# A change to a kernel

A Trainium2 kernel in raw Bass. Each change is traced through the code before it is run; then its result is given, and at the end why.

## The inputs

From the reference program:

~~~python
D_MODEL = 1024
BATCH = 1
SEQ = 1024
DEPTH = 1
DEC_BATCH = 8
DEC_SEQ = 1
PAST_LEN = 512
PAGE_SIZE = 128
HEAD_DIM = 64
DIL_GROUPS = ((128, 1), (512, 4), (2048, 16))
HEADS_PER_GROUP = 4
N_ATTN_HEADS = HEADS_PER_GROUP * len(DIL_GROUPS)
ATTN_W = N_ATTN_HEADS * HEAD_DIM
ATTN_OUT_W = HEADS_PER_GROUP * HEAD_DIM
STRIDE_STEPS = 128
CHUNK = 128
SG_GROUPS = 4
SG_GROUP_W = 128
SG_W = SG_GROUPS * SG_GROUP_W
D_FF = -(-8 * D_MODEL // (3 * 256)) * 256
IN_W = 3 * ATTN_W + 2 * SG_W + 2 * D_MODEL
EPS = 1e-6
SCALE = HEAD_DIM ** -0.5
NEG = -1e30
kernel_name = 'gated_dilated_attn_gmlp_decoder_step'
_drawn_inputs = setup_inputs
def setup_inputs(seed: int = 0) -> dict:
    key = jax.random.key(seed)
    ks = jax.random.split(key, 24)
    f32 = jnp.float32
    def nrm(k, shape, scale):
        return jax.random.normal(k, shape, f32) * scale
    def gain(k, shape):
        return 1.0 + 0.05 * jax.random.normal(k, shape, f32)
    cache_len = [min(w, PAST_LEN) for (w, _) in DIL_GROUPS]
    return {
        'x_prompt': nrm(ks[0], (BATCH, SEQ, D_MODEL), 1.0),
        'x_sample': nrm(ks[1], (DEC_BATCH, DEC_SEQ, D_MODEL), 1.0),
        'cache_win0': nrm(ks[2], (DEPTH, DEC_BATCH, cache_len[0], 2, HEADS_PER_GROUP, HEAD_DIM), 1.0),
        'cache_win1': nrm(ks[3], (DEPTH, DEC_BATCH, cache_len[1], 2, HEADS_PER_GROUP, HEAD_DIM), 1.0),
        'cache_win2': nrm(ks[4], (DEPTH, DEC_BATCH, cache_len[2], 2, HEADS_PER_GROUP, HEAD_DIM), 1.0),
        'g_mix_pre': gain(ks[5], (DEPTH, D_MODEL)),
        'g_mix_post': gain(ks[6], (DEPTH, D_MODEL)),
        'g_ffn_pre': gain(ks[7], (DEPTH, D_MODEL)),
        'g_ffn_post': gain(ks[8], (DEPTH, D_MODEL)),
        'w_in': nrm(ks[9], (DEPTH, D_MODEL, IN_W), D_MODEL ** -0.5),
        'ln_v_g': gain(ks[10], (DEPTH, SG_W)),
        'ln_v_b': nrm(ks[11], (DEPTH, SG_W), 0.02),
        'w_sg': nrm(ks[12], (DEPTH, SG_GROUPS, CHUNK, CHUNK), 0.5 * CHUNK ** -0.5),
        'b_sg': 1.0 + nrm(ks[13], (DEPTH, SG_GROUPS, CHUNK), 0.1),
        'w_proj_attn': nrm(ks[14], (DEPTH, ATTN_OUT_W, D_MODEL), ATTN_OUT_W ** -0.5),
        'w_proj_sg': nrm(ks[15], (DEPTH, SG_W, D_MODEL), SG_W ** -0.5),
        'w_out': nrm(ks[16], (DEPTH, D_MODEL, D_MODEL), D_MODEL ** -0.5),
        'w_gate': nrm(ks[17], (DEPTH, D_MODEL, D_FF), D_MODEL ** -0.5),
        'w_up': nrm(ks[18], (DEPTH, D_MODEL, D_FF), D_MODEL ** -0.5),
        'w_down': nrm(ks[19], (DEPTH, D_FF, D_MODEL), D_FF ** -0.5),
    }
def setup_inputs(seed=0):
    import zlib
    import numpy as np
    out = dict(_drawn_inputs(seed))
    spreads = {}
    factors = {'ln_v_b': 2.759}
    for name, (base, spread) in spreads.items():
        noise = np.random.default_rng([zlib.crc32(name.encode()), seed]).standard_normal(out[name].shape)
        drawn = base * np.exp(spread * noise) if base else spread * noise
        out[name] = __import__('jax').numpy.asarray(drawn.astype(out[name].dtype))
    for name, factor in factors.items():
        out[name] = (out[name] * factor).astype(out[name].dtype)
    return out
~~~

## The kernel

This version passes the check below. Parts that the changes do not touch are left out, as marked.

~~~python
from contextlib import ExitStack
import concourse.bass as bass
from concourse import mybir
ALU = mybir.AluOpType
ACT = mybir.ActivationFunctionType
F32 = mybir.dt.float32
F32R = mybir.dt.float32r
BF16 = mybir.dt.bfloat16
I32 = mybir.dt.int32
P = 128
D = 1024
KD = D // P
SEQ = 1024
NS = 8
NT = SEQ + NS
TG = NT // 3
HD = 64
SLOTS = 4
GROUPS = 3
# ... lines 20 to 31 left out
STAGES = [("uv", 8, 8), ("qkv0", 9, 9), ("pb", 4, 8), ("gb0", 4, 4), ("qkv1", 9, 9), ("gb1", 4, 4),
          ("ga", 8, 8), ("pa", 2, 8), ("wo", 8, 8), ("ffn", 60, 80), ("tail", 6, 12)]
U0, M0 = {}, {}
_u = _m = 0
for _name, _nu, _nm in STAGES:
    U0[_name], M0[_name] = _u, _m
# ... lines 38 to 40 left out
FG = 4
# ... lines 42 to 46 left out
def gates_done(n):
    return [c // KD for c in gate_chunks(n) if c % KD == KD - 1]
# ... lines 49 to 54 left out
    def link(self, ins):
        ins.then_inc(self.sem, 1)
        self.n += 1
        self.eng.wait_ge(self.sem, self.term + self.n)
# ... lines 59 to 63 left out
def build(nc, A, O):
    ctx = ExitStack()
    sem = lambda name: ctx.enter_context(nc.semaphore(name))
    base = (nc.sbuf_base + 31) // 32 * 32
    RB = KD * NT * 4
    R = [base + RB * i for i in range(5)]
    W = base + 5 * RB
    R4 = base + 4 * RB
    X = R4 + RB
    W = nc.sbuf_usable_end // 32 * 32 - 6 * 4096
    XEND = W
    def at(name, shape, dt, off):
        n = 4 if dt in (F32, F32R, I32) else 2
        for s in shape[1:]:
            n *= s
        assert off + n <= nc.sbuf_usable_end, (name, off, n)
        return nc.alloc_sbuf_tensor_at(name, shape, dt, offset=off), off + (n + 31) // 32 * 32
    with ctx:
        w_raw = [at(f"w_raw{i}", [P, 8 * P], F32, W + 4096 * i)[0] for i in range(2)]
        w_hi = [at(f"w_hi{i}", [P, 8 * P], F32R, W + 4096 * (2 + i))[0] for i in range(2)]
        w_lo = [at(f"w_lo{i}", [P, 8 * P], F32R, W + 4096 * (4 + i))[0] for i in range(2)]
        h_hi, _ = at("h_hi", [P, KD, NT], F32R, R[0])
        h_lo, _ = at("h_lo", [P, KD, NT], F32R, R[1])
        xT, _ = at("xT", [P, KD, NT], F32, R[0])
        oa_hi, _o = at("oa_hi", [P, 2, NT], F32R, R[1])
        oa_lo, _o = at("oa_lo", [P, 2, NT], F32R, _o)
        pt, _o = at("pt", [P, 4, TG], F32, _o)
        f_hi, _ = at("f_hi", [P, KD, NT], F32R, R[1])
        mb, _ = at("mb", [P, KD, NT], F32, R[2])
        m_hi, _ = at("m_hi", [P, KD, NT], F32R, R[2])
        f_lo, _ = at("f_lo", [P, KD, NT], F32R, R[2])
        uv, _ = at("uv", [P, 8, NT], F32, R[3])
        ob_hi, _o = at("ob_hi", [P, 4, NT], F32R, R[3])
        ob_lo, _ = at("ob_lo", [P, 4, NT], F32R, _o)
        m_lo, _ = at("m_lo", [P, KD, NT], F32R, R[3])
        y2, _ = at("y2", [P, KD, NT], F32, R[3])
        g_pre, _o = at("g_pre", [P, D], F32, R[2])
        lnvg, _o = at("lnvg", [P, SGW], F32, _o)
        lnvb, _o = at("lnvb", [P, SGW], F32, _o)
        bsg, _o = at("bsg", [P, 4, P], F32, _o)
        wsg, _o = at("wsg", [P, 4, P], F32, _o)
        wsT, _o = at("wsT", [P, 4, P], F32, _o)
        vc, _o = at("vc", [P, 4, P], F32, _o)
        vt, _o = at("vt", [P, SGW], F32, _o)
        mixt, _o = at("mixt", [P, 4, P], F32, _o)
        w00, _o = at("w00", [NS, 8], F32, _o)
        vw, _o = at("vw", [NS, SGW], F32, _o)
        iot, _o = at("iot", [P, 256], I32, _o)
        iom, _o = at("iom", [P, 256], I32, _o)
        gpack, _o = at("gpack", [24, P], F32, _o)
        assert _o <= R[3]
# ... lines 115 to 121 stand in the diff
        assert _o <= R[4]
        cv, _o = at("cv", [P, 24, 256], F32, R[3] + 2 * NT * 4)
        assert _o <= R[4]
# ... lines 125 to 130 stand in the diff
        a_hi, _o = at("a_hi", [P, FG, NT], F32R, R4)
        a_lo, _ = at("a_lo", [P, FG, NT], F32R, _o)
        xin = [at(f"xin{i}", [P, D], F32, R4 + 4096 * i)[0] for i in range(8)]
        xins, _ = at("xins", [P, D], F32, X)
        m_main, _o = at("m_main", [P, 7, P], BF16, VTO)
        m_edge, _o = at("m_edge", [P, 32, 7], BF16, _o)
        m_far, _o = at("m_far", [P, 2, 256], BF16, _o)
        e_now, _o = at("e_now", [P, 32, 4], BF16, _o)
        ident, _o = at("ident", [P, P], F32, _o)
        ones, _o = at("ones", [P, P], F32, _o)
        gains, _o = at("gains", [P, 3, KD], F32, _o)
        sqkv, _o = at("sqkv", [P, 2, 9, NS], F32, _o)
        stat, _o = at("stat", [P, 64], F32, _o)
        assert _o <= XEND, (_o, XEND)
        kraw, _o = at("kraw", [P, 2, 256], F32, X)
        qb, _o = at("qb", [P, 2, 256], F32, _o)
        kq, _o = at("kq", [P, 2, 256], F32, _o)
        qz, _o = at("qz", [P, 2, 3, NS, 2], F32, _o)
        sst, _o = at("sst", [P, 2, 96], F32, _o)
        ssr, _o = at("ssr", [32, 320], F32, _o)
        spT, _o = at("spT", [P, 6, 32], F32, _o)
        smask, _o = at("smask", [32, 3, NS], F32, _o)
        svt, _o = at("svt", [NS, 3, 2, 256], F32, _o)
        assert _o <= VTO, (_o, VTO)
        qtok, _ = at("qtok", [NS, GROUPS, 256], F32, VTO)
        nt_, _o = at("nt_", [P, 3, TG], F32, X)
        sg, _ = at("sg", [P, NT], F32, _o)
        xre = [at(f"xre{i}", [P, D], F32, R[1] + 4096 * i)[0] for i in range(8)]
        xres, _ = at("xres", [P, D], F32, X)
        acc, _o = at("acc", [P, 3, TG], F32, X + 6 * TG * 4)
        diag, _o = at("diag", [P, 3, P], F32, _o)
        sq, _o = at("sq", [P, 2, TG], F32, _o)
        assert _o <= VTO, (_o, VTO)
        diag2, _ = at("diag2", [P, 3, P], F32, VTO)
        r2, _ = at("r2", [P, 3, TG], F32, X + 6 * TG * 4)
        yt, _ = at("yt", [P, 8, D], F32, R4)
        yts, _ = at("yts", [NS, D], F32, X)
# ... lines 168 to 181 left out
        full = [sem(f"bank_full{i}") for i in range(3)]
# ... lines 183 to 191 left out
        ln_u, ln_v, ln_t, ln_var, ln_sd, ln_n, ln_mix, ln_o, ln_hi, ln_lo, ln_w, ln_wt = [sem("ln_" + s) for s in (
            "gelu_u", "gelu_v", "turned", "var", "sd", "normalised", "mixed", "gated", "hi", "lo", "weighted", "wturned")]
        sgv_out = sem("sg_v_stored")
        kv_t, kv_d = sem("kv_turned"), sem("kv_stored")
        kv_c = [sem("kv_copied_act"), sem("kv_copied_dve")]
        at_q, at_s, at_m, at_p, at_t0, at_t1, at_c0, at_c1, at_pv, at_o, at_ot, at_oc, at_g, at_gu = [sem("at_" + s) for s in (
# ... lines 198 to 211 left out
        n_s, n_v, n_sd, n_d, n_b = [[sem(f"norm{i}_{name}") for i in range(3)] for name in ("sum", "var", "sd", "diag", "spread")]
# ... lines 213 to 228 left out
        def _(sp):
# ... lines 230 to 260 left out
            def store_kv(pair):
                sp.wait_ge(kv_c[0], 6 * (pair + 1))
                sp.wait_ge(kv_c[1], 5 * (pair + 1))
                for g, name in enumerate(("kv_prompt_g0", "kv_prompt_g1", "kv_prompt_g2")):
                    for kv in range(2):
                        dst = O[name][0, 0, :, kv, 2 * pair:2 * pair + 2, :].rearrange("s h d -> s (h d)")
                        src = vtok if kv else kst
                        for half in ((0, 1) if g == 2 else (1,)):
                            for r in range(4):
# ... lines 270 to 273 left out
                                if g == 0:
                                    sp.dma_start(dst[r:P:4, :], src[96:128, tile, :]).then_inc(kv_d, 16)
                                else:
                                    first = 512 * half if g == 2 else 0
                                    sp.dma_start(dst[first + r:first + 512:4, :], src[:, tile, :]).then_inc(kv_d, 16)
# ... lines 279 to 286 left out
            for i in range(4):
                u = U0["gb0"] + i
# ... lines 289 to 304 left out
            for i in range(8):
                u = U0["ga"] + i
                load_w(u, u % 2, chunks(w_in, 0, 8, GA_COL + P * i, P), 8)
                if i == 1:
                    sp.wait_ge(at_oc, 17)
                    sp.wait_ge(at_gu, 26)
                    sp.wait_ge(kv_d, 16 * 64)
# ... lines 312 to 317 left out
            for g in range(GROUPS):
# ... lines 319 to 335 left out
            with sp.Fori(0, ROUNDS) as i:
                for j in range(FG):
                    u = U0["ffn"] + 12 * i + 2 * j
                    load_w(u, 0, chunks(wg, 0, 8, 512 * i + P * j, P), 8)
                    load_w(u + 1, 1, chunks(wu, 0, 8, 512 * i + P * j, P), 8)
                for j in range(4):
                    u = U0["ffn"] + 12 * i + 8 + j
# ... lines 343 to 357 left out
            sp.wait_ge(kv_d, 16 * 64)
# ... lines 359 to 361 left out
        def _(pe):
# ... lines 363 to 370 left out
            def job(m, par, b, tg, kc, width, hi, lo, out=None, wait=True, aside=None):
# ... lines 372 to 378 left out
                return ins.then_inc(full[tg], 1)
# ... lines 380 to 389 left out
            def pair(U, M, hi, lo, after_pair, before=None, aside={}):
                for n in range(6):
                    tg, j = n // 2, n % 2
                    if tg == 0:
                        pe.wait_ge(w_lo_s, U + j + 1)
# ... lines 395 to 402 left out
                    job(M + j, (U + j) % 2, 0, tg, 8, P, hi, lo, bank[n % 3], wait=False, aside=aside.get(n))
# ... lines 404 to 441 left out
            def kv_turns(pair):
# ... lines 443 to 446 left out
                for g in range(GROUPS):
# ... lines 448 to 466 left out
                    pe.wait_ge(ws_c, 1)
                for g in range(4):
                    ins = turn(psT[0][0:n, P * g:P * g + P], vc[:, g, 0:n])
                ins.then_inc(ln_t, 1)
            def ln_mixing(c):
                if c == 0:
                    pe.wait_ge(ws_c, 1)
                if c < 8:
                    pe.wait_ge(ln_n, c + 1)
                    if c:
                        pe.wait_ge(ln_o, c)
                    for g in range(4):
                        ins = mm(psA[:, P * g:P * g + P], vt[:, P * g:P * g + P], wsT[:, g, :], start=True, stop=True)
                else:
                    pe.wait_ge(ln_w, 1)
                    pe.wait_ge(ln_o, 8)
                    for g in range(4):
                        ins = turn(psA[:, P * g:P * g + NS], vw[:, P * g:P * g + P])
                ins.then_inc(ln_mix, 1)
            for j in range(9):
                u, m = U0["qkv0"] + j, M0["qkv0"] + j
                def after(b, tg, j=j):
                    if tg == 0:
                        ln_turn(j)
                    if tg == 2:
                        ln_mixing(j)
                unit(u, m, u % 2, 8, h_hi, h_lo, after=after)
            kv_turns(0)
            pe.wait_ge(ln_lo, 9)
            with pe.Fori(0, 2) as i:
# ... lines 497 to 502 stand in the diff
                    pe.wait_ge(at_q, 2 * T + 2)
                    pe.wait_ge(at_m, N + 1)
                    kr = qk[:, 3, 0:SEQ].rearrange("p (c i) -> p c i", c=4)
                    w = P * (hh + 1)
                    mm(psA[:, :].rearrange("p (c i) -> p c i", c=4), qst[:, hh, e, 0, :], kr[:, :, P * hh:P * hh + P],
                       start=True, stop=True)
                    if hh:
                        mm(psC[:, 0:P].rearrange("p (i c) -> p i c", c=4), qst[:, hh, e, 0, :],
                           kr.rearrange("p c i -> p i c")[:, 96:128, :], start=True, stop=True)
                    for g in (1, 2):
                        ins = mm(psB[:, w * (g - 1):w * g], qst[:, hh, e, g, :], qk[:, 3 + g, bass.ds(256 * r, w)],
                                 start=True, stop=True)
                    ins.then_inc(at_s, 1)
                def turns(i, n):
                    N, nb = 16 * pair + 8 * i + n, 9 if n // 2 % 2 else 6
                    pe.wait_ge(at_p, N + 1)
                    pe.wait_ge(at_c0, N + 1)
                    pe.wait_ge(at_c1, N + 1)
                    for b in range(nb):
                        if b == 8:
                            pe.wait_ge(at_o, N + 1)
                            pe.wait_ge(at_oc, 8 * pair + 4 * i + n // 2 + 1)
                        out = psO[:, 256:384] if b == 8 else psT[b // 4][:, P * (b % 4):P * (b % 4) + P]
                        ins = turn(out, pr[:, n % 2, P * b:P * b + P])
                        if b == 3:
                            ins.then_inc(at_t0, 1)
                    ins.then_inc(at_t1, 1)
                def pv(i, n):
                    r, hh, e = 2 * i + n // 4, n // 2 % 2, n % 2
                    N = 16 * pair + 8 * i + n
# ... lines 533 to 550 left out
                def gates(i, n):
                    for c in gate_chunks(n):
                        q, k = c // KD, c % KD
                        if k == 0:
                            if q % 3 == 0:
                                pe.wait_ge(w_lo_s, U + 2 * i + q // 3 + 1)
                            pe.wait_ge(free[q % 3], M + 2 * i + q // 3 + 1)
                            pe.wait_ge(free[(q - 2) % 3], M + 2 * i + (q - 2) // 3 + 2)
                        ins = product3(gbank[q % 2], (U + q // 3) % 2, slice(P * k, P * k + P), h_hi, h_lo, k, q % 3,
                                       k == 0, k == KD - 1)
                        if k == KD - 1:
                            ins.then_inc(full[q % 3], 1)
# ... lines 563 to 580 left out
            attention(0, U0["gb0"], M0["gb0"])
# ... lines 582 to 586 left out
            def sample_step(j, tg):
                if j == 0 and tg == 0:
                    for g in range(GROUPS):
# ... lines 590 to 596 left out
                elif j == 5 and tg == 0:
                    pe.wait_ge(s_nc, 5)
                    pe.wait_ge(s_qz, 1)
                    for g in range(GROUPS):
# ... lines 601 to 604 left out
                elif j == 5 and tg == 1:
# ... lines 606 to 610 left out
                    for g in range(GROUPS):
                        ins = turn(psC[0:32, 288 + 8 * g:296 + 8 * g], sst[0:NS, 1, 32 * g:32 * g + 32])
                    ins.then_inc(s_rows, 1)
                elif j == 6 and tg == 0:
# ... lines 615 to 618 left out
                    for g in range(GROUPS):
                        ins = turn(psA[0:NS, 96 + 32 * g:128 + 32 * g], ssr[:, 288 + 8 * g:296 + 8 * g])
                    ins.then_inc(s_pt, 1)
            def sample_pv(c):
                if c == 0:
                    pe.wait_ge(s_ptc, 3)
                for p in range(2):
                    if c < GROUPS:
# ... lines 627 to 630 left out
                    if c == GROUPS and p == 0:
                        pe.wait_ge(sv_in, 16 * 24)
                    kk = c - GROUPS
# ... lines 634 to 697 left out
            def ffn_round(i):
                first = isinstance(i, int)
                if first:
                    pair(U0["ffn"], M0["ffn"], f_hi, f_lo, True, f_ready, {
                        0: {1: lambda: norm_spread(1, 0)}, 1: {4: lambda: norm_sum(0, 2)},
                        2: {1: lambda: norm_spread(1, 1)}, 4: {1: lambda: norm_spread(1, 2)}})
                for j in range(2 if first else 0, 2 * FG):
                    unit(U0["ffn"] + 12 * i + j, M0["ffn"] + 16 * i + j, j % 2, 8, f_hi, f_lo,
                         before=after_pair(M0["ffn"]) if first and j == 2 else None)
                for j in range(4):
                    unit(U0["ffn"] + 12 * i + 8 + j, M0["ffn"] + 16 * i + 8 + 2 * j, j % 2, 4, a_hi, a_lo,
# ... lines 709 to 758 left out
        def _(act):
# ... lines 760 to 763 left out
            def split(u, par, m_used):
                act.wait_ge(w_in_s[par], 16 * (u // 2 + 1) if isinstance(u, int) else u)
                if m_used is not None:
                    act.wait_ge(full[2], m_used)
                fn(w_hi[par][:], w_raw[par][:], ACT.Copy).then_inc(w_hi_s, 1)
            def split_in(u0, per, i, j, m_used):
                u = u0 + j + 2
                par = u % 2
                if isinstance(i, int):
                    u += per * i
                    if u < UNITS:
                        split(u, par, m_used)
                    return
                act.wait_ge(w_in_s[par], 16 * (u // 2 + 1) + 8 * per * i)
                act.wait_ge(full[2], m_used)
                fn(w_hi[par][:], w_raw[par][:], ACT.Copy).then_inc(w_hi_s, 1)
# ... lines 780 to 790 left out
            def first_copies(tg, js=(0, 1)):
                for j in js:
                    act.wait_ge(full[tg], j + 1)
# ... lines 794 to 815 left out
            split_in(0, 2, 0, 0, 1)
            first_copies(2, [1])
            split_in(0, 2, 0, 1, 2)
# ... lines 819 to 822 left out
            with act.Fori(1, 4) as i:
                for j in range(2):
                    for tg in range(3):
                        act.wait_ge(full[tg], 2 * i + j + 1)
                        fn(uv[:, 2 * i + j, tgc[tg]], bank[tg][:, 0:TG], ACT.Copy).then_inc(free[tg], 1)
                    split_in(0, 2, i, j, 2 * i + j + 1)
            def qkv_copy(pair, j, tg):
                act.wait_ge(full[tg], M0[f"qkv{pair}"] + j + 1)
                src = bank[tg][:, 0:TG]
                n = TG // 4 if tg < 2 else (SEQ - 2 * TG) // 4
                last = []
                if j < 6:
                    out = qk[:, j, 0:SEQ].rearrange("p (r i) -> p r i", r=4)[:, :, TG // 4 * tg:TG // 4 * tg + n]
                    a = fn(out, src[:, 0:4 * n].rearrange("p (i r) -> p r i", r=4), ACT.Copy)
                else:
                    a = fn(vT[:, j - 6, TG * tg:TG * tg + 4 * n], src[:, 0:4 * n], ACT.Copy)
                if tg == 2:
                    a.then_inc(act_s, 1)
                    a = fn(sqkv[:, pair, j, :], src[:, 4 * n:TG], ACT.Copy)
                    act.wait_ge(act_s, 9 * pair + j + 1)
                a.then_inc(free[tg], 1)
            def kv_copy(pair):
                for a in range(0, 11, 2):
                    act.wait_ge(kv_t, 11 * pair + a + 1)
                    n = 1 if a == 6 else 4
                    out = vtok[:, 4 * a:4 * a + n] if a < 7 else kst[:, 4 * (a - 7):4 * (a - 7) + 4]
                    fn(out, by4(psK[a % 4])[:, 0:n], ACT.Copy).then_inc(kv_c[0], 1)
            def gelus(c):
                n = P if c < 8 else NS
                cols = slice(P * c, P * c + n)
                if c:
                    act.wait_ge(ln_t, c)
                fn(vc[:, :, 0:n], uv[:, 4:8, cols], ACT.Gelu_apprx_tanh).then_inc(ln_v, 1)
                fn(uv[:, 0:4, cols], uv[:, 0:4, cols], ACT.Gelu_apprx_tanh).then_inc(ln_u, 1)
            for tg in range(3):
                act.wait_ge(free[tg], M0["qkv0"] + 1)
            gelus(0)
            for j in range(9):
                n = P if j < 8 else NS
                rows = n
                qkv_copy(0, j, 0)
# ... lines 864 to 874 stand in the diff
            with act.Fori(0, 2) as i:
                for j in range(2):
                    for b in range(2):
                        for tg in range(3):
                            m = 4 * i + 2 * j + b
                            act.wait_ge(full[tg], M0["pb"] + m + 1)
                            fn(mb[:, m, tgc[tg]], bank[tg][:, 0:TG], ACT.Copy, scale=0.5).then_inc(free[tg], 1)
                    split_in(U0["pb"], 2, i, j, M0["pb"] + 4 * i + 2 * j + 2)
            def attention(pair, U, M):
                def probs(i, n):
                    N, w = 16 * pair + 8 * i + n, 1152 if n // 2 % 2 else 768
                    act.wait_ge(at_m, N + 2)
                    fn(pr[:, n % 2, 0:w], pr[:, n % 2, 0:w], ACT.Exp, scale=SCALE, bias=stat[:, 48 + n % 2:49 + n % 2],
                       accum_out=stat[:, 50 + n % 2:51 + n % 2]).then_inc(at_p, 1)
                def copy0(i, n):
                    N = 16 * pair + 8 * i + n
                    act.wait_ge(at_t0, N + 1)
                    act.wait_ge(at_pv, N + 1)
                    fn(prT[:, 0:4, :], by4(psT[0]), ACT.Copy).then_inc(at_c0, 1)
                def ocopy(i, t):
                    T = 8 * pair + 4 * i + t
                    act.wait_ge(at_ot, T + 3)
                    out = oaT[:, pair, 0:SEQ].rearrange("p (h i r) -> p h r i", h=2, r=4)
                    fn(out[:, t % 2, bass.ds(2 * i + t // 2, 1), :].rearrange("p o i -> p (o i)"), psO[:, 384:512],
                       ACT.Copy).then_inc(at_oc, 1)
                def gate(i, q):
                    m, G = M + 2 * i + q // 3, 12 * pair + 6 * i + q
                    act.wait_ge(full[q % 3], m + 1)
                    act.wait_ge(at_gu, G + 1)
                    fn(gt[:, q % 2, :], gbank[q % 2][:, 0:TG], ACT.Tanh, scale=0.5).then_inc(free[q % 3], 1)
                    if q % 3 == 2:
                        split_in(U, 2, i, q // 3, m + 1)
                with act.Fori(0, 2) as i:
                    probs(i, 0)
                    gate(i, 0)
                    for n in range(1, 9):
# ... lines 911 to 915 left out
                        for q in gates_done(n):
                            gate(i, q)
                    ocopy(i, 3)
            attention(0, U0["gb0"], M0["gb0"])
            for j in range(9):
                if j == 6:
                    act.wait_ge(kv_d, 16 * 32)
                for tg in range(3):
                    qkv_copy(1, j, tg)
                split_in(U0["qkv1"], 0, 0, j, M0["qkv1"] + j + 1)
            kv_copy(1)
            attention(1, U0["gb1"], M0["gb1"])
            def oa_high(tg):
                act.wait_ge(full[tg], M0["pa"])
                fn(oa_hi[:, :, tgc[tg]], oaT[:, :, tgc[tg]], ACT.Copy).then_inc(oa_h, 1)
            act.wait_ge(kv_d, 16 * 64)
            for j in range(8):
                for tg in range(3):
                    act.wait_ge(full[tg], M0["ga"] + j + 1)
# ... lines 935 to 941 left out
                if j < 7:
                    split_in(U0["ga"], 0, 0, j, M0["ga"] + j + 1)
            act.wait_ge(s_oa, 2)
            oa_high(2)
            split_in(U0["ga"], 0, 0, 7, M0["ga"] + 8)
            for k in range(24):
                act.wait_ge(m_t, k + 1)
                fn(m_hi[:, k // 3, tgc[k % 3]], pt[:, 2 * (k % 2) + 1, :], ACT.Copy).then_inc(m_h, 1)
                if k % 12 == 11:
                    split_in(U0["pa"], 0, 0, k // 12, M0["pa"] + 4 * (k // 12) + 4)
# ... lines 952 to 955 left out
            def y1_copy(j, tg, src):
                act.wait_ge(full[tg], M0["wo"] + j + 1)
                fn(y1[:, j, tgc[tg]], src[:, 0:TG], ACT.Copy).then_inc(free[tg], 1)
            for j in range(WT):
# ... lines 960 to 963 left out
                split_in(U0["wo"], 0, 0, j, M0["wo"] + j + 1)
# ... lines 965 to 973 left out
            def y1_pair(n):
                y1_copy(WT + n % 2, n // 2, bank[n % 3])
            def r2_copy(tg):
                act.wait_ge(n_b[1], tg + 1)
                fn(r2[:, tg, :], psT[1][:, 0:TG], ACT.Copy).then_inc(r2_s, 1)
            def silu(m, tg):
                act.wait_ge(free[tg], m + 2)
                fn(sg[:, tgc[tg]], sg[:, tgc[tg]], ACT.Silu).then_inc(ff_sg, 1)
            def a_high(m, j, tg):
                act.wait_ge(free[tg], m + 2)
                fn(a_hi[:, j, tgc[tg]], sq[:, (3 * j + tg) % 2, :], ACT.Copy).then_inc(ff_h, 1)
            for n in range(3):
                y1_pair(n)
            root(0, 0)
            y1_pair(3)
            squares(0, range(0, 3))
            y1_pair(4)
            split_in(U0["wo"], 0, 0, 6, M0["wo"] + 7)
            squares(0, range(3, 7))
            y1_pair(5)
            split_in(U0["wo"], 0, 0, 7, M0["wo"] + 8)
            squares(0, range(7, 8))
            for tg in range(3):
                if tg < 2:
                    root(0, tg + 1)
                root(1, tg)
                r2_copy(tg)
                m = M0["ffn"]
                if tg < 2:
                    squares(tg + 1, range(0, 3))
# ... lines 1004 to 1011 stand in the diff
                    m = M0["ffn"] + 16 * i + 2 * j
                    for tg in range(3):
                        silu(m, tg)
                    split_in(U0["ffn"], 12, i, 2 * j, m + 1)
                    for tg in range(3):
                        a_high(m + 1, j, tg)
                    split_in(U0["ffn"], 12, i, 2 * j + 1, m + 2)
                for j in range(4):
                    split_in(U0["ffn"], 12, i, 8 + j, M0["ffn"] + 16 * i + 8 + 2 * j + 2)
            ffn_round(0)
            with act.Fori(1, ROUNDS) as i:
                ffn_round(i)
            for j in range(2):
                m = M0["tail"] + 2 * j
                for tg in range(3):
                    silu(m, tg)
                split_in(U0["tail"], 0, 0, 2 * j, m + 1)
                for tg in range(3):
                    a_high(m + 1, j, tg)
                split_in(U0["tail"], 0, 0, 2 * j + 1, m + 2)
            act.wait_ge(ff_l, 3 * KF + 2)
            for k in range(24):
                tg, b = k // 8, k % 8
                act.wait_ge(free[tg], M0["tail"] + 4 + b + 2)
                if k >= 2:
                    act.wait_ge(y2_a, k - 1)
                fn(sq[:, k % 2, :], y2[:, b, tgc[tg]], ACT.Square).then_inc(y2_q, 1)
                if k in (13, 21):
                    root(2, 0 if k == 13 else 1)
            root(2, 2)
# ... lines 1042 to 1047 left out
        def _(dve):
# ... lines 1049 to 1059 left out
            def lo_in(u0, per, i, j):
                par = (u0 + j) % 2
                u = u0 + j + 2 + per * i
                if not isinstance(u, int) or u < UNITS:
                    lo_split(u, par)
# ... lines 1065 to 1095 left out
            with dve.Fori(0, 4) as i:
                for j in range(2):
                    lo_in(0, 2, i, j)
            def kv_copy(pair):
                if pair:
                    dve.wait_ge(kv_d, 16 * 32)
# ... lines 1102 to 1106 left out
            for c in range(9):
# ... lines 1108 to 1134 left out
                v.tensor_tensor(ob_lo[:, :, cols], mixt[:, :, 0:n], ob_hi[:, :, cols].bitcast(F32), ALU.subtract
                                ).then_inc(ln_lo, 1)
                dve.wait_ge(ln_lo, c + 1)
                lo_in(U0["qkv0"], 0, 0, c)
            kv_copy(0)
            with dve.Fori(0, 2) as i:
                for j in range(2):
                    lo_in(U0["pb"], 2, i, j)
            dve.wait_ge(masks_s, 1)
            def attention(pair, U, M):
# ... lines 1145 to 1148 left out
                    w = P * (hh + 1)
                    dve.wait_ge(at_s, N + 4)
                    dve.wait_ge(at_t1, N + 1)
                    if n % 4 == 0:
                        st.link(v.tensor_copy(m_now[:], m_main[:, bass.ds(3 - r, 4), :]))
                        st.link(v.tensor_copy(e_now[:], m_edge[:, :, bass.ds(3 - r, 4)]))
                    v.memset(stat[:, 63:64], 0.0)
                    def add_max(out, in0, in1, accum):
                        return v.tensor_tensor_reduce(out, in0, in1, 1.0, NEG, ALU.add, ALU.max, accum)
                    far = add_max(pr[:, s_, 512:512 + 2 * w].rearrange("p (g i) -> p g i", g=2),
                                  psB[:, 0:2 * w].rearrange("p (g i) -> p g i", g=2), m_far[:, :, 256 - w:256], mx[1])
                    st.mark(far)
                    if hh:
                        st.mark(add_max(pr[:, s_, 1024:1152].rearrange("p (i c) -> p i c", c=4),
                                        psC[:, 0:P].rearrange("p (i c) -> p i c", c=4), e_now[:], mx[2]))
                    st.link(add_max(pr[:, s_, 0:512].rearrange("p (c i) -> p c i", c=4),
                                    psA[:, :].rearrange("p (c i) -> p c i", c=4), m_now[:], mx[0]))
                    if hh:
                        st.link(v.tensor_scalar(mx[0], mx[0], mx[2], None, ALU.max))
                    v.tensor_scalar(stat[:, 48 + s_:49 + s_], mx[0], mx[1], -SCALE, ALU.max, ALU.mult).then_inc(at_m, 1)
                def copy1(i, n):
                    N, hh = 16 * pair + 8 * i + n, n // 2 % 2
                    dve.wait_ge(at_t1, N + 3)
                    dve.wait_ge(at_pv, N + 1)
                    ins = v.tensor_copy(prT[:, 4:8 if hh else 6, :], by4(psT[1])[:, 0:4 if hh else 2])
                    if hh:
                        st.link(ins)
                        ins = v.tensor_copy(prT[:, 8, :], psO[:, 256:384])
                    ins.then_inc(at_c1, 1)
                def gated(i, q):
                    G = 12 * pair + 6 * i + q
# ... lines 1180 to 1187 stand in the diff
                    dve.wait_ge(at_pv, N + 2)
                    dve.wait_ge(at_ot, T + 1)
                    st.link(v.reciprocal(stat[:, 52:53], stat[:, 50 + e:51 + e]))
                    v.tensor_scalar(otok[:, n // 2 % 2, HD * e:HD * e + HD], psO[:, P:P + HD], stat[:, 52:53], None, ALU.mult
                                    ).then_inc(at_o, 1)
                with dve.Fori(0, 2) as i:
                    st.enter(i, 4 * 2 + 4 * 4 + 4 + 4 + 8)
                    maxima(i, 0)
                    gated(i, 0)
                    for n in range(1, 9):
                        copy1(i, n - 1)
                        if n < 8:
                            maxima(i, n)
# ... lines 1201 to 1206 stand in the diff
                lo_in(U0["qkv1"], 0, 0, j)
            kv_copy(1)
            attention(1, U0["gb1"], M0["gb1"])
            dve.wait_ge(kv_d, 16 * 64)
            dve.wait_ge(at_oc, 17)
            st.link(v.memset(qz[:], 0.0))
            for p in range(2):
                for e in range(2):
                    hd = slice(HD * e, HD * e + HD)
                    st.link(v.tensor_copy(qz[hd, p, :, :, e], sqkv[hd, p, 0:3, :]))
            dve.sem_inc(s_qz, 1)
            dve.wait_ge(s_nt, 1)
            for g in range(GROUPS):
                v.tensor_copy(svt[:, g].rearrange("b k c -> b (k c)"), [psA, psB, psC][g][0:NS, :]).then_inc(s_nc, 1)
            v.tensor_copy(qtok[:, 0:2, :].rearrange("b g c -> b (g c)"), psT[0][0:NS, :]).then_inc(s_nc, 1)
            v.tensor_copy(qtok[:, 2, :], psT[1][0:NS, 0:256]).then_inc(s_nc, 1)
            def oa_low(tg):
                dve.wait_ge(oa_h, tg + 1)
                v.tensor_tensor(oa_lo[:, :, tgc[tg]], oaT[:, :, tgc[tg]], oa_hi[:, :, tgc[tg]].bitcast(F32), ALU.subtract
                                ).then_inc(oa_s, 1)
            def k_scores(kk):
                n, g = kk // 3, kk % 3
                ck = CKEYS[g]
                dve.wait_ge(sk_in[kk % 2], 16 * (kk // 2 + 1))
                dve.wait_ge(sq_in[kk % 2], 16 * (kk // 2 + 1))
                if kk >= 2:
                    dve.wait_ge(s_sc, kk - 1)
                v.tensor_tensor(kq[0:ck, kk % 2, :], kraw[0:ck, kk % 2, :], qb[0:ck, kk % 2, :], ALU.mult).then_inc(s_kq, 1)
                dve.wait_ge(s_kq, kk + 1)
                v.tensor_reduce(sst[0:ck, 0, 32 * g + 4 * n:32 * g + 4 * n + 4],
                                kq[0:ck, kk % 2, :].rearrange("p (s d) -> p s d", d=HD), mybir.AxisListType.X, ALU.add
                                ).then_inc(s_sc, 1)
            for j in range(8):
# ... lines 1240 to 1260 left out
                else:
                    lo_in(U0["ga"], 0, 0, j)
# ... lines 1263 to 1269 left out
            lo_in(U0["ga"], 0, 0, 7)
            def merge_product(k):
                m, tg = k // 3, k % 3
                dve.wait_ge(full[tg], M0["pa"] + m + 1)
# ... lines 1274 to 1278 left out
            for k in range(24):
# ... lines 1280 to 1287 left out
                if k in (14, 23):
                    lo_in(U0["pa"], 0, 0, k // 15)
# ... lines 1290 to 1294 left out
            for j in range(WT):
# ... lines 1296 to 1298 left out
                lo_in(U0["wo"], 0, 0, j)
# ... lines 1300 to 1344 left out
                                               f_hi[:, n, tgc[tg]].bitcast(F32), ALU.mult, ALU.subtract).then_inc(f_l, 1)
            def gate(m, tg, src):
                dve.wait_ge(full[tg], m + 1)
                v.tensor_tensor(sg[:, tgc[tg]], src[:, 0:TG], r2[:, tg, :], ALU.mult).then_inc(free[tg], 1)
            def product(m, j, tg, g3, src):
                dve.wait_ge(full[tg], m + 1)
                dve.wait_ge(ff_sg, g3 + 1)
                dve.wait_ge(ff_l, g3 + 1)
                v.tensor_tensor(sq[:, (3 * j + tg) % 2, :], src[:, 0:TG], sg[:, tgc[tg]], ALU.mult).then_inc(free[tg], 1)
            def y2_add(m, c, tg, src, first=False):
                dve.wait_ge(full[tg], m + 1)
                part = y2[:, c, tgc[tg]]
                if first:
                    v.tensor_copy(part, src[:, 0:TG]).then_inc(free[tg], 1)
                else:
                    v.tensor_tensor(part, part, src[:, 0:TG], ALU.add).then_inc(free[tg], 1)
            head(0, 0)
            tail(0, 0)
            apply(0, {6: lambda: lo_in(U0["wo"], 0, 0, 6)})
            lo_in(U0["wo"], 0, 0, 7)
            for tg in range(3):
                if tg < 2:
                    head(0, tg + 1)
                head(1, tg)
                if tg < 2:
                    tail(0, tg + 1)
                tail(1, tg)
                def gate_first(tg=tg):
                    dve.wait_ge(r2_s, tg + 1)
                    gate(M0["ffn"], tg, bank[2 * tg % 3])
                if tg < 2:
# ... lines 1376 to 1383 stand in the diff
                for j in range(1 if first else 0, FG):
                    for tg in range(3):
                        gate(M0["ffn"] + 16 * i + 2 * j, tg, bank[tg])
                    lo_in(U0["ffn"], 12, i, 2 * j)
                    for tg in range(3):
                        product(M0["ffn"] + 16 * i + 2 * j + 1, j, tg, 12 * i + 3 * j + tg, bank[tg])
                    lo_in(U0["ffn"], 12, i, 2 * j + 1)
                for j in range(4):
                    for b in range(2):
                        for tg in range(3):
                            y2_add(M0["ffn"] + 16 * i + 8 + 2 * j + b, 2 * j + b, tg, bank[tg], first)
                    lo_in(U0["ffn"], 12, i, 8 + j)
            ffn_round(0)
            with dve.Fori(1, ROUNDS) as i:
                ffn_round(i)
            for j in range(2):
                for tg in range(3):
                    gate(M0["tail"] + 2 * j, tg, bank[tg])
                lo_in(U0["tail"], 0, 0, 2 * j)
                for tg in range(3):
                    product(M0["tail"] + 2 * j + 1, j, tg, 12 * ROUNDS + 3 * j + tg, bank[tg])
                lo_in(U0["tail"], 0, 0, 2 * j + 1)
            def z_term(tg, m):
                dve.wait_ge(n_b[2], tg + 1)
                part = y2[:, m, tgc[tg]]
                v.scalar_tensor_tensor(part, part, gains[:, 2, m:m + 1], psR[tg % 2][:, 0:TG], ALU.mult, ALU.mult
                                       ).then_inc(z_t, 1)
            def z_add(tg, m):
                dve.wait_ge(z_t, 8 * tg + m + 1)
                part = xT[:, m, tgc[tg]]
                v.tensor_tensor(part, part, y2[:, m, tgc[tg]], ALU.add).then_inc(z_s[0], 1)
# ... lines 1415 to 1440 left out
        @block.gpsimd
        def _(pool):
            g_ = nc.gpsimd
            st = Steps(pool, pool_s)
            pool.sem_inc(ff_l, 2)
            st.link(g_.memset(ident[:], 0.0))
            g_.affine_select(out=ident[:], in_=ident[:], compare_op=ALU.not_equal, fill=1.0, base=0, pattern=[[-1, P]],
                             channel_multiplier=1).then_inc(ident_s, 1)
            pool.wait_ge(gpre_in, 16)
            for t in range(9):
                src, rows = (xin[t], P) if t < 8 else (xins, NS)
                pool.wait_ge(x_sq, t + 1)
                g_.tensor_tensor(src[0:rows, :], src[0:rows, :], g_pre[0:rows, :], ALU.mult).then_inc(x_g, 1)
            pool.wait_ge(small_in, 96)
            for g in range(4):
                g_.affine_select(out=wsg[:, g, :], in_=wsg[:, g, :], compare_op=ALU.is_ge, fill=0.0, base=0,
                                 pattern=[[-1, P]], channel_multiplier=1).then_inc(tril_s, 1)
            def keep(t, base_, pattern, mult):
                return g_.affine_select(out=t, in_=t, compare_op=ALU.is_ge, fill=NEG, base=base_, pattern=pattern,
                                        channel_multiplier=mult)
            g_.iota(iot[:], pattern=[[-1, 256]], base=P, channel_multiplier=1).then_inc(iota_s, 1)
            st.link(g_.memset(ones[:], 1.0))
            st.link(g_.memset(m_main[:], 0.0))
            st.link(keep(m_main[:], 3, [[-1, 7], [-4, P]], 4))
            st.link(keep(m_main[:], 125, [[1, 7], [4, P]], -4))
            st.link(g_.memset(m_edge[:], 0.0))
            st.link(keep(m_edge[:], -3, [[4, 32], [1, 7]], -4))
            st.link(g_.memset(m_far[:, 0, :], 0.0))
            st.link(keep(m_far[:, 0, :], P, [[-1, 256]], 1))
            st.link(keep(m_far[:, 0, :], 0, [[1, 256]], -1))
# ... lines 1471 to 1476 stand in the diff
                    for e in range(2):
                        hd = slice(HD * e, HD * e + HD)
                        g_.tensor_copy(qst[hd, t % 2, e], qk[hd, 0:3, bass.ds(256 * (2 * i + t // 2) + P * (t % 2), P)]
                                       ).then_inc(at_q, 1)
                with pool.Fori(0, 2) as i:
# ... lines 1482 to 1494 stand in the diff
            st.link(g_.memset(smask[:], 0.0))
            st.link(g_.affine_select(out=smask[:], in_=smask[:], compare_op=ALU.is_ge, fill=NEG, base=0,
                                     pattern=[[0, 3], [-4, NS]], channel_multiplier=1))
            g_.affine_select(out=smask[:], in_=smask[:], compare_op=ALU.is_ge, fill=NEG, base=3,
                             pattern=[[0, 3], [4, NS]], channel_multiplier=-1).then_inc(masks_s, 1)
            for k in range(24):
                pool.wait_ge(m_h, k + 1)
                g_.tensor_tensor(m_lo[:, k // 3, tgc[k % 3]], pt[:, 2 * (k % 2) + 1, :],
                                 m_hi[:, k // 3, tgc[k % 3]].bitcast(F32), ALU.subtract).then_inc(m_l, 1)
            sums = 0
            def y1_square(m, tg):
                nonlocal sums
                pool.wait_ge(free[tg], M0["wo"] + m + 2)
                y = y1[:, m, tgc[tg]]
                if m == 0:
                    g_.tensor_tensor(acc[:, tg, :], y, y, ALU.mult).then_inc(y1_a, 1)
                else:
                    pool.wait_ge(y1_a, sums)
                    st.link(g_.tensor_tensor(sq[:, 0, :], y, y, ALU.mult))
                    g_.tensor_tensor(acc[:, tg, :], acc[:, tg, :], sq[:, 0, :], ALU.add).then_inc(y1_a, 1)
                sums += 1
            def x1_add(tg, ms):
                for m in ms:
                    k = 8 * tg + m
                    pool.wait_ge(x1_t, k + 1)
                    part = xT[:, m, tgc[tg]]
                    g_.tensor_tensor(part, part, nt_[:, k % 3, :], ALU.add).then_inc(x1_s, 1)
            for k in range(3 * WT):
                y1_square(k // 3, k % 3)
            for t in range(2):
# ... lines 1525 to 1533 left out
            def a_low(j, tg, g3):
                pool.wait_ge(ff_h, g3 + 1)
                g_.tensor_tensor(a_lo[:, j, tgc[tg]], sq[:, (3 * j + tg) % 2, :], a_hi[:, j, tgc[tg]].bitcast(F32),
# ... lines 1537 to 1551 left out
            for k in range(24):
                pool.wait_ge(y2_q, k + 1)
                if k % 8 == 0:
                    g_.tensor_scalar(acc[:, k // 8, :], sq[:, k % 2, :], 1.0, 1.0, ALU.mult, ALU.mult).then_inc(y2_a, 1)
                else:
                    pool.wait_ge(y2_a, k)
                    g_.tensor_tensor(acc[:, k // 8, :], acc[:, k // 8, :], sq[:, k % 2, :], ALU.add).then_inc(y2_a, 1)
            for tg, m in [(0, m) for m in range(8)] + [(2, 6), (2, 7)]:
                pool.wait_ge(z_t, 8 * tg + m + 1)
                part = xT[:, m, tgc[tg]]
                g_.tensor_tensor(part, part, y2[:, m, tgc[tg]], ALU.add).then_inc(z_s[1], 1)
# ... lines 1563 to 1570 left out
def kernel(**inputs):
# ... lines 1572 to 1584 left out
    return tuple(r.results[0][f"out_{name}"] for name, _ in _OUTS)
~~~

## The check

Each version is built for the chip and then run in the instruction-level simulator with its race detector on. The run must end, and the outputs must be finite and agree with the reference within bounds. A version can fail by a data race, a semaphore race, a deadlock, NaN or inf, wrong values, a read of memory that it has not written, or a refusal by the build. The simulator fills memory that was never written with NaN and refuses most reads of bytes that still belong to an earlier tile.

## Change 1, to the kernel above

~~~diff
--- before.py
+++ after.py
@@ -115,7 +115,7 @@
         oaT, _o = at("oaT", [P, 2, NT], F32, R[3])
         pr, _o = at("pr", [P, 2, 1152], F32, _o)
         prT, _o = at("prT", [P, 9, P], F32, _o)
-        qst, _o = at("qst", [P, 2, 2, GROUPS, P], F32, _o)
+        qst1, _o = at("qst1", [P, 2, 2, GROUPS, P], F32, _o)
         otok, _o = at("otok", [P, 2, P], F32, _o)
         gt, _o = at("gt", [P, 2, TG], F32, _o)
         m_now, _o = at("m_now", [P, 4, P], BF16, _o)
@@ -125,6 +125,7 @@
         qk, _o = at("qk", [P, 6, NT], F32, R4)
         vtok, _o = at("vtok", [P, 25, P], F32, _o)
         kst, _ = at("kst", [P, 16, P], F32, _o)
+        qst0, _ = at("qst0", [P, 2, 2, GROUPS, P], F32, _o)
         vT, VTO = at("vT", [P, GROUPS, NT], F32, _o)
         ga, _ = at("ga", [P, KD, NT], F32, R4)
         y1, _ = at("y1", [P, KD, NT], F32, R4)
@@ -497,6 +498,7 @@
                 for j in range(2):
                     unit(U0["pb"] + 2 * i + j, M0["pb"] + 4 * i + 2 * j, (U0["pb"] + j) % 2, 4, ob_hi, ob_lo)
             def attention(pair, U, M):
+                qst = (qst0, qst1)[pair]
                 def scores(i, n):
                     r, hh, e = 2 * i + n // 4, n // 2 % 2, n % 2
                     N, T = 16 * pair + 8 * i + n, 8 * pair + 4 * i + n // 2
@@ -864,11 +866,11 @@
                 act.wait_ge(ln_var, j + 1)
                 fn(stat[0:rows, 40:41], stat[0:rows, 39:40], ACT.Sqrt).then_inc(ln_sd, 1)
                 qkv_copy(0, j, 1)
+                if j < 8:
+                    gelus(j + 1)
                 qkv_copy(0, j, 2)
                 act.wait_ge(ln_o, j + 1)
                 fn(ob_hi[:, :, P * j:P * j + n], mixt[:, :, 0:n], ACT.Copy).then_inc(ln_hi, 1)
-                if j < 8:
-                    gelus(j + 1)
                 split_in(U0["qkv0"], 0, 0, j, M0["qkv0"] + j + 1)
             kv_copy(0)
             act.wait_ge(sgv_out, 16)
@@ -1004,8 +1006,9 @@
                 silu(m, tg)
                 if tg < 2:
                     squares(tg + 1, range(3, 8))
+                else:
+                    split_in(U0["ffn"], 0, 0, 0, M0["ffn"] + 1)
                 a_high(m + 1, 0, tg)
-            split_in(U0["ffn"], 0, 0, 0, M0["ffn"] + 1)
             split_in(U0["ffn"], 0, 0, 1, M0["ffn"] + 2)
             def ffn_round(i):
                 for j in range(1 if isinstance(i, int) else 0, FG):
@@ -1180,8 +1183,6 @@
                     part = mb[:, bass.ds(4 * pair + 2 * i + q // 3, 1), tgc[q % 3]].rearrange("p o t -> p (o t)")
                     dve.wait_ge(free[q % 3], M + 2 * i + q // 3 + 2)
                     v.scalar_tensor_tensor(part, gt[:, q % 2, :], 1.0, part, ALU.add, ALU.mult).then_inc(at_gu, 1)
-                    if q % 3 == 2:
-                        lo_in(U, 2, i, q // 3)
                 def outputs(i, n):
                     N, T = 16 * pair + 8 * i + n, 8 * pair + 4 * i + n // 2
                     e = n % 2
@@ -1201,6 +1202,10 @@
                         for q in gates_done(n):
                             gated(i, q)
                         outputs(i, n - 1)
+                        if 2 in gates_done(n):
+                            lo_in(U, 2, i, 0)
+                        if 5 in gates_done(n):
+                            lo_in(U, 2, i, 1)
                 st.leave(2)
             attention(0, U0["gb0"], M0["gb0"])
             for j in range(9):
@@ -1376,8 +1381,8 @@
                     apply(tg + 1, {5: gate_first})
                 else:
                     gate_first()
+                    lo_in(U0["ffn"], 0, 0, 0)
                 product(M0["ffn"] + 1, 0, tg, tg, bank[(2 * tg + 1) % 3])
-            lo_in(U0["ffn"], 0, 0, 0)
             lo_in(U0["ffn"], 0, 0, 1)
             def ffn_round(i):
                 first = isinstance(i, int)
@@ -1471,6 +1476,7 @@
             pool.wait_ge(far_s, 1)
             keep(m_far[:, 1, :], P, [[-1, 256]], 1).then_inc(masks_s, 1)
             def queries(pair):
+                qst = (qst0, qst1)[pair]
                 def tile(i, t):
                     T = 8 * pair + 4 * i + t
                     pool.wait_ge(at_s, 2 * T + 1)
@@ -1482,13 +1488,14 @@
                     for t in range(4):
                         tile(i, t)
             for pair in range(2):
+                if pair == 0:
+                    pool.wait_ge(kv_d, 16 * 32)
+                else:
+                    pool.wait_ge(full[2], M0["gb0"])
+                    pool.wait_ge(at_q, 16)
+                st.link(g_.memset((qst0, qst1)[pair][:], 0.0))
                 for tg in range(3):
                     pool.wait_ge(free[tg], M0[f"qkv{pair}"] + 10)
-                if pair == 0:
-                    pool.wait_ge(ln_lo, 9)
-                    for tg in range(3):
-                        pool.wait_ge(full[tg], M0["gb0"])
-                    st.link(g_.memset(qst[:], 0.0))
                 queries(pair)
             pool.wait_ge(kv_d, 16 * 64)
             pool.wait_ge(at_pv, 33)
~~~

### Trace

1. The hunks in order.
- Layout: `qst` becomes `qst1` in place, in R[3].
- Layout: new `qst0`, F32 [P,2,2,3,128], at the `_o` after `vtok`, the offset of `kst` and `vT`.
- PE `attention`: picks `qst` by pair.
- ACT qkv0 loop: `gelus(j + 1)` moves ahead of `qkv_copy(0, j, 2)` and the `ob_hi` copy; `vc`, `uv`, `ln_t`, `ln_v`, `ln_u`.
- ACT ffn start: `split_in(...,0,...)` moves ahead of the tg 2 `a_high`; `w_hi[0]`.
- DVE `gated` loses `lo_in`; it returns after `outputs(i, n - 1)`; `w_lo`.
- DVE ffn start: `lo_in(U0["ffn"],0,0,0)` moves ahead of the tg 2 `product`.
- Pool: `queries` picks `qst`; waits on `ln_lo` and three `full` are replaced by `kv_d` 512 (pair 0), or `full[2]` and `at_q` 16 (pair 1); a memset per pair.

2. Bytes of `qst0`. `qk` is 6*1032*4 = 24768 and `vtok` 25*128*4 = 12800, so `_o` is R4+37568. `qst0` takes 2*2*3*128*4 = 6144 and ends at R4+43712. `kst` takes 8192 from the same start and `vT` 12384. No total grows, since `vT` still sets VTO. `xins` is X..X+4096, that is up to R4+33024+4096 = R4+37120, below the start. `kraw`, `qb` and `kq` overlap it, but their loads come in the `ga` phase, after attention 1. The overlap to examine is `kst`/`vT` only.

3. Can the pair 0 memset of `qst0` land on `kst` or `vT` bytes still being read? Stores per pair: g0 4, g1 4, g2 8, times two kinds = 32, so `kv_d` 16*32 is exactly pair 0 complete, each DMA adding 16. Pair 1's stores need `kv_c` 12 and 10, which need attention 0 first, so they cannot fill the count. The Trainium skill's DMA page says that the full increment means all the data has landed, so every `kst` read is over. The `kst` copies waited on `kv_t` a+1 >= 8, after the earlier turns of `vT` on PE, which complete in order. The memset is closed on its readers.

4. When is `vT` next written? ACT's `qkv_copy(1, 6, tg)` waits `full[tg]` >= M0["qkv1"]+7. That matmul follows every score matmul of attention 0 on PE, and the TensorE page of the Trainium skill states that matmuls start and complete in program order. The scores waited on `at_q` 2T+2, so Pool's copies into `qst0` precede them, and the linked memset precedes the copies. Hence `vT` is written after the last use of `qst0`. Columns j = 0..5 of qkv1 go to `qk`, elsewhere.

5. Does Pool's wait on `kv_d` before attention 0 make a cycle? The stores depend on `kv_copy(0)` on ACT and on DVE, and on `kv_turns(0)` on PE; all three come before pb and before any `at_q` wait. None depends on Pool's queries. SP's position matters: `store_kv(0)` must be issued before a load that waits on attention 0. Its call is among lines left out, between 279 and 304. A call after the third gb0 load would hang, because that load needs a gate's progress. The printed lines do not decide this, and no fault follows from them. The natural place is after the pb loads.

6. Slots of `qst`. Pool's tile waits `at_s` 2T+1; `maxima` waits N+4 for score N, so three are pre-counted. T=0 and T=1 pass at once; T=2 needs 5, that is scores 0 and 1 done, which frees slot 0. T=8 needs 17, or 14 scores, and writes a different buffer anyway. Both halves not copied stay zero: the memset covers each buffer once, with `st.link` waiting on Pool's own completion.

7. `qst1` in R[3]: oaT 8256 + pr 9216 + prT 4608 gives 22080..28224, over `ob_lo` (16512..33024). Its readers are the pb matmuls. `full[2]` >= M0["gb0"] is met by tg 2 of the last pb job, PE's last there, so all pb reads are complete. The `ob_lo` writes by DVE precede them through PE's `ln_lo` 9. `at_q` 16 is 8 tiles times 2, Pool's own count, so it is reached. `cv` also overlaps, but it is for the sample step. Memsetting during attention 0 meets only `oaT`, `pr`, `prT`, `otok`, `gt`, `m_now`, in other bytes.

8. With pair 0 no longer waiting on pb, do other R[3] buffers lose an order? `pr` is first written by `maxima` after `at_s` N+4, from scores behind pb on PE; `gt` after `full` of gb0. Neither leaned on Pool's removed waits. `qk` is read after `free[tg]` M0+10, the ninth copy.

9. `gelus(j+1)` early. It waits `ln_t` j+1, raised by `ln_turn(j)` in PE's `after` at tg 0 of unit j, whose result bank is freed by `qkv_copy(0,j,0)`. No dependence on the tg 2 copy or on `ln_o`, so no cycle. `vc` is rewritten only after the turns that read it. Columns of `uv` for j+1 differ from the `ob_hi` and `ob_lo` columns of j. Was `ln_v` previously implying that DVE had read psT[0] of chunk j? PE's `ln_mixing(j)` waits `ln_n` j+1 at tg 2 of unit j, before `ln_turn(j+1)`, so that still holds. `mixt` is protected: DVE's `ob_lo` of chunk c waits its own `ln_lo` c+1 before the next chunk, and it uses `ob_hi` from the same copy. Trip 0, trip 4 and trip 7 (c = 8, NS columns) behave alike; j = 8 calls none.

10. The ffn start. U0["ffn"] = 56, so unit 58 uses parity 0. In `pair`, unit 56's last job is n=4; it raises `full[2]` to M0+1, exactly what `split` waits for. ACT has already issued `silu(m, 2)`, which DVE's tg 2 gate feeds, before the split. DVE's `lo_in` follows that gate, and `product` tg 2 comes next, with `ff_sg` already on its way. `a_high` tg 2 waits for `product`, after the split in ACT's order. The chain gate, silu, split, lo, product, a_high has no back edge. Parity 1 (unit 57) is untouched by it.

11. `lo_in` after `outputs`. For i=0 it produces units U+2 and U+3; PE needs them in `gates` at i=1, q=0 and q=3. At i=0, U and U+1 came from pb. `outputs(i, n-1)` waits on pv of the same iteration, which needs `copy0` and `copy1`, already issued. At i=1 the results are the first units of qkv1, needed after the loop. ACT's split runs in `gate` at q = 2 and 5, at the same n, ahead of it. The order inside `gate_chunks` is left out, but ACT's loop uses the same `gates_done(n)`, so q=2 and q=5 each appear once. The `st.enter` constant counts links that the printed diff neither adds nor removes.

12. Weighing: no fault appears in the printed lines. The riskiest new access is Pool's memset of `qst0` over `kst`, closed by `pool.wait_ge(kv_d, 16 * 32)`, and ACT's later `vT` write over `qst0`, closed by `act.wait_ge(full[tg], ...)`. The residue is the unseen place of `store_kv(0)`, which could give a hang. The forecast is a pass.

Verdict before the run: it passes the check (chance of passing: 86 in 100).

### Result

The version passed the check.

## Why change 1 passed

A near version failed with a data race:

~~~text
RaceCondition: Serialization hazard (Pool instruction with Q7 core 0 writing SBUF partitions 64-79 then Pool instruction with Q7 core 4 writing SBUF partitions 64-79): the earlier instruction is Pool instruction #48 and engine Pool is only synchronized with Pool instructions through #44 when the current instruction issues; two Q7 cores both reading, or both writing, the same 16 SBUF partitions at the same time can corrupt data and hang the Pool engine (seen on trn2 hardware). Make the Pool engine wait for the earlier instruction's completion before it issues the current one.
Earlier instruction:
[cut]
~~~

From that version to this one:

~~~diff
--- before.py
+++ after.py
@@ -1493,4 +1493,5 @@
                 else:
                     pool.wait_ge(full[2], M0["gb0"])
+                    pool.wait_ge(at_q, 16)
                 st.link(g_.memset((qst0, qst1)[pair][:], 0.0))
                 for tg in range(3):
~~~

The easiest place to break is the new Pool memset for pair 1, `st.link(g_.memset((qst0, qst1)[pair][:], 0.0))`. It directly follows pair 0's query copies on the same engine.

The buffers differ, so byte overlap is not the danger. The e=1 copies write `hd` partitions 64 to 127. Counted from that start partition, core 0 handles 64 to 79. The 128-partition memset starts at 0, so core 4 handles 64 to 79. The Trainium skill's GPSIMD page says that consecutive Pool instructions are no barrier between Q7 cores; the message adds that two cores writing the same 16 partitions at once is a hazard. That rule decides the case.

`pool.wait_ge(at_q, 16)` orders them: 2 loop trips times 4 tiles times 2 copies give 16 increments, so every pair 0 copy has completed.

Without that line, the near version's Pool was synchronized only through #44 while #48 was pending: core 0, then core 4, on 64-79. The part of the message shown does not name the code lines; #48 is likely the last e=1 copy, and the later instruction the pair 1 memset.

The earlier passing kernel had one memset of `qst`, before any query copy, so the pairing never arose.

On a chip. No chip run of this version is shown, and a pass in the simulator leaves that open.

The trace in hindsight. The forecast was right. Steps 3, 4 and 7 carried it, but partly: step 7 counted `at_q` 16 correctly and wrote only "Pool's own count, so it is reached", never saying what the wait prevents, and step 12 named the `qst0` memset as riskiest instead.

Step 2 is false in "`kraw`, `qb` and `kq` overlap it". `kraw` ends at R4+35072 and `qb` at R4+37120, below `qst0` at R4+37568; `kq` overlaps, and so do `qz`, `sst`, `ssr`, `spT`, `smask` and the start of `svt`.

Step 5 rested on the left-out place of the `store_kv` call; the result settles that no hang follows. Its sentence that the third gb0 load "needs a gate's progress" is not borne out by the printed lines: that unit, gb0+2, reuses the raw buffer of unit gb0+0, whose `split_in` and `lo_in` run in the pb loops, before attention 0; the first unit whose buffer is freed by a gate is the first of qkv1. Step 11 rested on unseen `gate_chunks`.

To carry over. When a Pool instruction is added after Pool instructions whose operands start at another partition, map each one's Q7 cores from its own start partition, and check that a completion wait separates two that reach the same 16 partitions through different cores, even in different buffers.
